# A change to a kernel

A Trainium2 kernel in raw Bass. Each change is traced through the code before it is run; then its result is given, and at the end why.

## The inputs

From the reference program:

~~~python
D_MODEL = 1024
BATCH = 1
SEQ = 256
DEPTH = 2
N_MEM = 256
EPS = 1e-6
Q_BLOCK = 128
FFN_DIM = 2816
A_HEADS = 4
A_Q_LORA = 384
A_KV_LORA = 256
A_NOPE = 128
A_ROPE = 64
A_V = 128
ROPE_BASE = 10000.0
B_HEADS = 4
B_HEAD_DIM = 128
B_WIDTH = B_HEADS * B_HEAD_DIM
B_CONV = 4
B_CHUNK = 128
C_HEADS = 8
C_Q_LORA = 384
C_KV_LORA = 256
C_NOPE = 128
C_V = 128
IDX_HEADS = 8
IDX_DIM = 64
TOPK_MAX = 256
X_HEADS = 4
X_HEAD_DIM = 128
AB_IN = A_Q_LORA + A_KV_LORA + A_ROPE + 3 * B_WIDTH
AB_SPLITS = (A_Q_LORA, A_Q_LORA + A_KV_LORA, A_Q_LORA + A_KV_LORA + A_ROPE,
             A_Q_LORA + A_KV_LORA + A_ROPE + B_WIDTH, A_Q_LORA + A_KV_LORA + A_ROPE + 2 * B_WIDTH)
AB_MIX = A_HEADS * A_V + B_WIDTH
C_IN = C_Q_LORA + C_KV_LORA + IDX_HEADS * IDX_DIM + IDX_DIM + IDX_HEADS
C_SPLITS = (C_Q_LORA, C_Q_LORA + C_KV_LORA, C_Q_LORA + C_KV_LORA + IDX_HEADS * IDX_DIM,
            C_Q_LORA + C_KV_LORA + IDX_HEADS * IDX_DIM + IDX_DIM)
N_EVEN = (DEPTH + 1) // 2
~~~

The reference program's inputs, by name, type and shape:

~~~text
x: float32 [1, 256, 1024]
mem: float32 [1, 256, 1024]
positions: int32 [1, 256]
norm_g: float32 [2, 8, 1024]
mem_norm_g: float32 [2, 1024]
ffn_w_gate: float32 [2, 2, 1024, 2816]
ffn_w_up: float32 [2, 2, 1024, 2816]
ffn_w_down: float32 [2, 2, 2816, 1024]
xa_wq: float32 [2, 1024, 512]
xa_wk: float32 [2, 1024, 512]
xa_wv: float32 [2, 1024, 512]
xa_wo: float32 [2, 512, 1024]
ab_w_in: float32 [1, 1024, 2240]
ab_w_out: float32 [1, 1024, 1024]
mla_cq_g: float32 [1, 384]
mla_ckv_g: float32 [1, 256]
mla_w_uq: float32 [1, 384, 768]
mla_w_ukv: float32 [1, 256, 1024]
ml_conv_w: float32 [1, 4, 512]
ml_conv_b: float32 [1, 512]
ml_wq: float32 [1, 4, 128, 128]
ml_wk: float32 [1, 4, 128, 128]
ml_w_gates: float32 [1, 1536, 8]
ml_b_gates: float32 [1, 8]
ml_gn_g: float32 [1, 512]
ml_skip: float32 [1, 512]
c_w_in: float32 [1, 1024, 1224]
c_w_out: float32 [1, 1024, 1024]
c_cq_g: float32 [1, 384]
c_ckv_g: float32 [1, 256]
c_w_uq: float32 [1, 384, 1024]
c_w_uk: float32 [1, 8, 256, 128]
c_w_uv: float32 [1, 8, 256, 128]
~~~

## The kernel

This version passes the check below. Parts that the changes do not touch are left out, as marked.

~~~python
import numpy as np
import concourse.bass as bass
from concourse import mybir
from contextlib import ExitStack
F32, F32R, I32 = mybir.dt.float32, mybir.dt.float32r, mybir.dt.int32
ALU, ACT, AX = mybir.AluOpType, mybir.ActivationFunctionType, mybir.AxisListType
P = 128
TOK, D, L = 256, 1024, 2
NT, KT = TOK // P, D // P
FF = 2816
PAIRS = FF // (2 * P)
EPS = 1e-6
# ... lines 13 to 19 left out
SUBS = 4 * L
# ... lines 21 to 29 left out
def weight_chunks(A):
# ... lines 31 to 33 left out
    def add(name, *parts, split=True, down=False):
        out.append((name, parts, split, down))
    def fill(s):
# ... lines 37 to 90 left out
UNITS = [("mla", t, i) for t in range(NT) for i in range(2)]
# ... lines 92 to 97 left out
XA_FILL = [["xv0.0", "xv0.1"], ["xv1.1"]]
# ... lines 99 to 103 left out
def bank_uses():
    out = []
    def fill(s):
# ... lines 107 to 113 left out
    def cross(l, s):
        u = units_of(f"xa{l}")
        fill(s)
        xv = XA_FILL[l]
# ... lines 118 to 144 left out
FFNS = {0: 0, 3: 1, 4: 2, 7: 3}
RAW_INPUT = (0, 2, 3, 4, 5, 6, 7)
# ... lines 147 to 151 left out
def build(nc, A, out):
    ctx = ExitStack()
    with ctx:
        def sb(name, shape, dt=F32):
            return ctx.enter_context(nc.sbuf_tensor(name, shape, dt))
        def sem(name):
            return ctx.enter_context(nc.semaphore(name))
# ... lines 159 to 168 left out
        QT = sb("QT", [P, 8, TOK])
# ... lines 170 to 200 left out
        NN = len(NORMS)
        ss = sb("ss", [P, NN, NT, 2])
        part = sb("part", [P, NN, NT])
        eps_in = sb("eps_in", [P, SUBS, NT])
        ms = sb("ms", [P, NN, NT])
        rstd = sb("rstd", [P, NN, NT])
# ... lines 207 to 215 left out
        psum = ctx.enter_context(nc.psum_tensor("psum", [P, 8, 512], F32))
        y = psum[:, 0:4, :].rearrange("p (t a) n -> p t (a n)", t=NT)
        xn = QT[:, :, :].rearrange("p a b -> p (a b)").rearrange("p (t n) -> p t n", t=NT)
        stage = KTs[:, :, :].rearrange("p a b -> p (a b)").rearrange("p (t n) -> p t n", t=NT)
# ... lines 220 to 237 left out
        mqT, mkT = QT[:, 4:8, :], KTs[:, 4:8, :]
# ... lines 239 to 257 left out
        C = {c[0]: n for n, c in enumerate(chunks)}
        n_split, n_down, seen_s, seen_d = [], [], 0, 1
        for _, _, split, down in chunks:
            seen_s, seen_d = seen_s + split, seen_d + down
            n_split.append(seen_s)
            n_down.append(seen_d)
# ... lines 264 to 267 left out
        squares, total = {}, 0
        for n in NORMS:
            total += 2 if n[:4] == "post" else 1
            squares[n] = total
# ... lines 272 to 275 left out
        down_done = sem("down_done")
# ... lines 277 to 279 left out
        rdiag_done, rbc_full, rbc_done = sem("rdiag_done"), sem("rbc_full"), sem("rbc_done")
        g_hi_done, g_lo_done = sem("g_hi_done"), sem("g_lo_done")
        square_done = [sem(f"square_done{t}") for t in range(NT)]
        rstd_done = [sem(f"rstd_done{t}") for t in range(NT)]
        xn_done = [sem(f"xn_done{t}") for t in range(NT)]
# ... lines 285 to 290 stand in the diff
        stage_done = sem("stage_done")
        mem_split = sem("mem_split")
        mem_hi_done = sem("mem_hi_done")
        mem_full = sem("mem_full")
        max_done, exp_done, prob_done = sem("max_done"), sem("exp_done"), sem("prob_done")
# ... lines 296 to 315 left out
        out_done = sem("out_done")
        PEEL, TURN = 1, 4
        TURNS = (PAIRS - PEEL - 2) // TURN
        assert PEEL + TURN * TURNS + 2 == PAIRS and 2 * TURN % BANKS == 0
        assert 3 * TURN % RING == 0 and 3 * TURN % RAWS == 0
        freed, count = {}, [0] * BANKS
        for n, name in enumerate(tickets):
            b = n % BANKS
            if name[0] in "GU":
                s, p = map(int, name[1:].split("."))
                v = FFNS[s] * PAIRS + p + 1
# ... lines 327 to 348 left out
        def used(c):
            name, _, _, down = chunks[c]
            if down:
                return down_done, n_down[c]
# ... lines 353 to 355 left out
        def gain(s, k):
            c = (s // 4 * 8 + 2 * (s % 4)) * KT + k
            return gcol[:, c:c + 1]
        CW, CB, GN, SK, CQ, CKV, CCQ, CCKV, MG = 0, 16, 20, 24, 28, 31, 33, 36, 38
        NP = MG + L * KT
        def mem_gain(name, k):
            c = MG + int(name[2]) * KT + k
            return pcol[:, c:c + 1]
        def query_scale(u):
# ... lines 365 to 370 stand in the diff
        @block.sync
        def _(sp):
            sp.dma_start(grow[:, :], A['norm_g'].rearrange("l j (k p) -> (l j k) p", p=P)).then_inc(gain_load, 16)
            for t in range(NT):
                sp.dma_start(x[:, t, :], A['x'][0, P * t:P * (t + 1), :]).then_inc(x_load[t], 16)
            def load_parameters():
                r = 0
                for name in ('ml_conv_w', 'ml_conv_b', 'ml_gn_g', 'ml_skip', 'mla_cq_g', 'mla_ckv_g', 'c_cq_g',
# ... lines 379 to 382 left out
                    sp.dma_start(prow[r:r + src.shape[0], :], src).then_inc(par_load, 16)
                    r += src.shape[0]
                assert r == NP
            def load(c, src=None, i=0):
                if n_split[c] > RAWS:
                    sp.wait_ge(split_lo, n_split[c] - RAWS + 3 * TURN * i)
# ... lines 389 to 392 left out
                for part in (chunks[c][1] if src is None else [src]):
                    n1 = n0 + part.shape[2]
                    sp.dma_start(dst[:, :, n0:n1], part).then_inc(raw_full[r], 16)
                    n0 = n1
            def load_resident(c):
                sp.wait_ge(*used(c - RING))
                n0 = 0
                for part in chunks[c][1]:
                    k, n = part.shape[1], part.shape[2]
                    sp.dma_start(w_raw[:, c % RING, n0:n0 + k * n].rearrange("p (k n) -> p k n", k=k), part)\
                        .then_inc(resident_full[chunks[c][0]], 16)
                    n0 += k * n
            def load_ffn(s):
# ... lines 406 to 409 left out
                for c in range(c0, c1):
                    load(c)
                    if c == 1:
                        sp.dma_start(stage, A['mem'][0].rearrange("(t p) n -> p t n", p=P)).then_inc(mem_load, 16)
                        load_parameters()
                with sp.Fori(0, TURNS) as i:
# ... lines 416 to 423 left out
                for c in range(c1 + 3 * TURN * TURNS, c0 + 3 * PAIRS):
                    load(c)
            c = 0
            while c < len(chunks):
                if chunks[c][0][0] == "G":
                    load_ffn(int(chunks[c][0][1:].split(".")[0]))
                    c += 3 * PAIRS
                else:
                    name = chunks[c][0]
                    if chunks[c][2]:
                        load(c)
                    elif name != "cb":
                        load_resident(c)
# ... lines 437 to 446 stand in the diff
            def link(ins):
                done[0] += 1
                ins.then_inc(pool_chain, 1)
                pool.wait_ge(pool_chain, done[0])
            def load_gain(s):
                row = A['norm_g'][s // 4, 2 * (s % 4) + 1:2 * (s % 4) + 2, :]
                pool.dma_start(gain_row[:, :], row.to_broadcast([P, D])).then_inc(gain_full, 16)
            link(pool.memset(ident[:, :], 0.0))
            link(pool.affine_select(out=ident[:, :], in_=ident[:, :], compare_op=ALU.not_equal, fill=1.0, base=0,
                                    pattern=[[-1, P]], channel_multiplier=1))
            pool.memset(minus_half[:, :], -0.5).then_inc(const_done, 1)
            def rms(name, t):
                n = norm_no[name]
                post = name[:4] == "post"
                sub = int(name[-1]) if name[-1].isdigit() else None
                f = 4.0 if post and sub in FFNS else float(HD) if name[:3] == "pre" and sub in CROSSES else 1.0
                eps = (eps_in[:, sub, t:t + 1] if post and sub in FFNS
                       else eps_in[:, 5, t:t + 1] if name in ("ccq", "cckv") else f * EPS)
                f /= NORM_WIDTH.get(name, D)
                if post:
                    pool.wait_ge(square_done[t], squares[name] - 1)
                    link(pool.tensor_scalar(part[:, n, t:t + 1], ss[:, n, t, 0:1], f, eps, ALU.mult, ALU.add))
                    eps = part[:, n, t:t + 1]
                pool.wait_ge(square_done[t], squares[name])
                link(pool.tensor_scalar(ms[:, n, t:t + 1], ss[:, n, t, post:post + 1], f, eps, ALU.mult, ALU.add))
                pool.tensor_tensor(rstd[:, n, t:t + 1], ms[:, n, t:t + 1], minus_half[:, 0:1], ALU.pow)\
                    .then_inc(rstd_done[t], 1)
                if name[:3] == "pre" and (sub in FFNS or sub == 5):
                    link(pool.tensor_scalar(eps_in[:, sub, t:t + 1], ms[:, n, t:t + 1],
                                            (4.0 if sub in FFNS else 1.0) * EPS, 0.0, ALU.mult, ALU.add))
# ... lines 477 to 492 left out
            pool.affine_select(out=upper[:, :], in_=ones[:, :], compare_op=ALU.is_ge, fill=0.0, base=0,
                               pattern=[[1, P]], channel_multiplier=-1)
            for t in range(NT):
                pool.affine_select(out=cmask[:, t, :], in_=cmask[:, t, :], compare_op=ALU.is_ge, fill=NEG,
# ... lines 497 to 499 left out
            for s in range(SUBS):
# ... lines 501 to 508 left out
                if s + 1 in RAW_INPUT:
                    for t in range(NT):
                        rms(f"post{s}", t)
                    for t in range(NT):
                        rms(f"pre{s + 1}", t)
                else:
                    for t in range(NT):
                        rms(f"post{s}", t)
                        if s + 1 < SUBS:
                            rms(f"pre{s + 1}", t)
                if s + 1 < SUBS:
                    for t in range(NT):
                        pool.wait_ge(x_done[t], s + 1)
                    load_gain(s + 1)
        @block.tensor
        def _(pe):
# ... lines 525 to 535 left out
            def ready(name):
                pe.wait_ge(*freed[name])
# ... lines 538 to 547 left out
            def input_ready(s, t, half):
                pe.wait_ge(input_done[t], 2 * s + half + 1)
            def feature_terms(o, hi, lo, a_hi, a_lo, j, gate=None):
                for k in range(KT):
# ... lines 552 to 557 left out
                    last = nc.tensor.matmul(o, wl, a_hi[:, k, :], start=False, stop=(k == KT - 1))
                return last
            def token_terms(o, hi, lo, a_hi, a_lo, t, gate=None):
                for k in range(KT):
# ... lines 562 to 566 left out
                    last = nc.tensor.matmul(o, al, hi[:, k, :], start=False, stop=(k == KT - 1))
# ... lines 568 to 582 left out
            def fill(s, half, out_=None):
# ... lines 584 to 586 left out
                if half == 0:
                    pe.wait_ge(mem_split, 4)
                    out_ = take(name)
                hi, lo = weights(C[name])
                terms = feature_terms if name[1] == "k" else token_terms
                last = terms(out_[:, TOK * half:TOK * (half + 1)], hi, lo, m_hi, m_lo, half)
                if half:
                    filled(name, last)
                return out_
# ... lines 596 to 602 stand in the diff
            def mixer_begin(s, names):
                out_ = fill(s, 0)
                if s not in RAW_INPUT:
                    input_transposes(s, 0)
                fill(s, 1, out_)
                outs = []
                for t in range(NT):
                    for n, name in enumerate(names):
# ... lines 611 to 617 left out
                        elif n == 0:
                            input_transposes(s, 1)
            def down_half(c, t, half, a_hi, a_lo, first, final):
                hi, lo = weights(c)
                for k in range(2):
                    ah, al = a_hi[:, k, P * t:P * (t + 1)], a_lo[:, k, P * t:P * (t + 1)]
                    for a, w in ((ah, hi), (ah, lo), (al, hi)):
                        last = nc.tensor.matmul(
                            psum[:, 2 * t + half, :], a, w[:, k, 512 * half:512 * (half + 1)],
                            start=(first and k == 0 and a is ah and w is hi),
                            stop=(final and k == 1 and a is al))
                return last
            def down_tile(c, t, a_hi, a_lo, first, final, i=0):
                hi, lo = weights(c, i)
                for k in range(2):
                    ah, al = a_hi[:, k, P * t:P * (t + 1)], a_lo[:, k, P * t:P * (t + 1)]
                    for a, w in ((ah, hi), (ah, lo), (al, hi)):
                        for half in range(2):
                            last = nc.tensor.matmul(
                                psum[:, 2 * t + half, :], a, w[:, k, 512 * half:512 * (half + 1)],
                                start=(first and k == 0 and a is ah and w is hi),
                                stop=(final and k == 1 and a is al))
                return last
            def down(c, a_hi, a_lo, first, i=0):
                for t in range(NT):
                    last = down_tile(c, t, a_hi, a_lo, first, False, i)
                last.then_inc(down_done, 1)
            def last_downs_0(pair, first=False, ready=None):
                for n, (c, a_hi, a_lo) in enumerate(pair[:-1]):
                    down_tile(c, 0, a_hi, a_lo, first and n == 0, False)
                if ready:
# ... lines 649 to 659 stand in the diff
                            last.then_inc(down_done, 1)
                        elif final:
                            last.then_inc(y1_half, 1)
            def transposes(name, tiles):
                out_ = take(name)
                for n, tile in enumerate(tiles):
                    last = nc.tensor.transpose(out_[:, P * n:P * (n + 1)], tile, ident[:, :])
                filled(name, last)
            def input_transposes(s, t):
# ... lines 669 to 679 stand in the diff
                    if k % 4 == 3:
                        ins.then_inc(turned[t], 1)
            def ffn(s):
                base = FFNS[s] * PAIRS
                def act_ready(p, i=0):
                    pe.wait_ge(g_lo_done, base + p + 1 + TURN * i)
                def triple(p, i=0):
# ... lines 687 to 694 left out
                    down(C[f"D{s}.{p}"], g_hi[:, p % 2], g_lo[:, p % 2], p == 0, i)
                def row_factors():
                    for t in range(NT):
                        pe.wait_ge(rdiag_done, NT * FFNS[s] + t + 1)
# ... lines 699 to 705 left out
                def memory_transposes():
                    for t in range(NT):
                        pe.wait_ge(xn_done[t], 1)
                    for k in range(KT):
                        for t in range(NT):
                            a = TOK * (k % 2) + P * t
                            last = nc.tensor.transpose(psum[:, k // 2, a:a + P], stage[:, t, P * k:P * (k + 1)],
# ... lines 713 to 727 left out
                p = PAIRS - 1
                feature_major(f"G{s}.{p}", h_hi, h_lo)
                feature_major(f"U{s}.{p}", h_hi, h_lo)
                pair = [(C[f"D{s}.{q}"], g_hi[:, q % 2], g_lo[:, q % 2]) for q in (p - 1, p)]
                act_ready(p - 1)
                last_downs_0(pair, ready=lambda: act_ready(p))
                last_downs_1(pair, s)
            def down_rows(name, i, first=False):
                down(C[f"{name}.{i}"], h_hi[:, 2 * i:2 * i + 2], h_lo[:, 2 * i:2 * i + 2], first)
            def last_rows(name, n):
                return [(C[f"{name}.{i}"], h_hi[:, 2 * i:2 * i + 2], h_lo[:, 2 * i:2 * i + 2]) for i in (n - 2, n - 1)]
            def scores(u):
                kind, t, pair = UNITS[u]
# ... lines 741 to 744 left out
                for j in range(2):
                    h = 2 * pair + j
                    o = out_[:, TOK * j:TOK * j + n]
                    rot = kind == "mla"
                    last = nc.tensor.matmul(o, QT[:, h, P * t:P * (t + 1)], keys[:, h, 0:n], start=True, stop=not rot)
                    if rot:
                        last = nc.tensor.matmul(o, qrT[:, pair, P * t:P * (t + 1)], krT[:, j, 0:n],
# ... lines 752 to 757 left out
            def values(u):
                kind, t, pair = UNITS[u]
                ready(f"pT{u}")
                out_ = take(f"pv{u}")
                n = key_tiles(u)
                for j in range(2):
                    h = 2 * pair + j
# ... lines 765 to 769 left out
                filled(f"pv{u}", last)
# ... lines 771 to 776 left out
            def cross(l, s, out_=None):
                u0, u1, u2, u3 = units_of(f"xa{l}")
                begin(s, out_)
                feature_major(f"xq{l}.0", h_hi, h_lo, gate=s)
                feature_major(f"xq{l}.1", h_hi, h_lo)
                ready(f"xq{l}.0")
                scores(u0)
                ready(f"xq{l}.1")
                scores(u1)
                xv = XA_FILL[l]
                token_major(xv[0], m_hi, m_lo)
                scores(u2)
                prob_transposes(u0)
                for name in xv[1:]:
                    token_major(name, m_hi, m_lo)
                prob_transposes(u1)
                scores(u3)
                ready(f"xv{l}.0")
                ready(f"xv{l}.1")
# ... lines 796 to 809 stand in the diff
            pe.wait_ge(gain_load, 16)
            out_ = take("gains")
            filled("gains", nc.tensor.transpose(out_[:, 0:P], grow[:, :], ident[:, :]))
            ffn(0)
            mixer_begin(1, ["ab.0", "ab.1"])
# ... lines 815 to 824 left out
            ready("cqT.0")
            ready("cqT.1")
            for i in range(2):
                w = resident(f"uq.{i}")
                hw = HD + ROPE
                up(f"uqn.{i}", [(slice(TOK * j, TOK * (j + 1)),
# ... lines 831 to 833 left out
                up(f"uqr.{i}", [(slice(P * t, P * (t + 1)),
                                       [(tile(latT[:, k, :], t), rope_w[:, k]) for k in range(3)])
                                      for t in range(NT)])
            ready("ckvT")
            w = resident("ukv")
            for i in range(2):
                up(f"kT.{i}", [(slice(TOK * j, TOK * (j + 1)),
# ... lines 841 to 843 left out
            for t in range(NT):
                up(f"v.{t}", [(slice(0, 512), [(tile(latT[:, 3 + k, :], t), v_w[:, k]) for k in range(2)])])
# ... lines 846 to 851 left out
            for i in range(2):
                up(f"mq.{i}", [(slice(TOK * j, TOK * (j + 1)), [(w[:, 2 * i + j, :], xcT[:, 2 * i + j, :])])
                               for j in range(2)])
            w = resident("mwk")
            for i in range(2):
                up(f"mk.{i}", [(slice(TOK * j, TOK * (j + 1)), [(w[:, 2 * i + j, :], xcT[:, 2 * i + j, :])])
                               for j in range(2)])
            ready("vm.0")
            ready("vm.1")
            for i in range(2):
                transposes(f"vmT.{i}", [vaug[:, t, 2 * i + j, 0:HD] for j in range(2) for t in range(NT)])
            for name in ("uqn.0", "uqn.1", "kT.0", "kT.1", "rT.0", "rT.1"):
                ready(name)
            scores(0)
            scores(1)
            for name in ("mq.0", "mq.1", "mk.0", "mk.1", "vmT.0", "vmT.1"):
                ready(name)
            pe.wait_ge(gates_load, 32)
            feats = [a[:, h, :] for a in (mqT, mkT, vmT) for h in range(4)]
            up("gT", [(slice(0, TOK), [(w_gates[:, k, :], f) for k, f in enumerate(feats)])], rows=8)
            up("ktok", [(slice(HD * h, HD * (h + 1)), [(xcT[:, h, 0:P], w[:, h, :])]) for h in range(4)])
            ready("gT")
# ... lines 874 to 882 left out
            up("cum", [(slice(0, 4), [(upper[:, :], lf[:, 0, :])]), (slice(4, 8), [(upper[:, :], lf[:, 1, :])]),
                       (slice(8, 12), [(ones[:, :], lf[:, 0, :])])])
            scores(2)
            scores(3)
            for t in range(NT):
                pe.wait_ge(diag_done, t + 1)
                up(f"arow.{t}", [(slice(0, 512), [(ones[:, :], dga[:, t].rearrange("p h n -> p (h n)"))])])
            feature_major("og.1", h_hi, h_lo)
            ready("v.0")
            ready("v.1")
            values(0)
            values(1)
            for t in range(NT):
                up(f"S.{t}", [(slice(P * h, P * (h + 1)), [(tile(mqT[:, h, :], t), tile(mkT[:, h, :], t))])
# ... lines 897 to 900 left out
            for i in range(2):
                up(f"state.{i}", [(slice(256 * j, 256 * j + HD + 1),
# ... lines 903 to 908 left out
            ready("state.0")
            ready("state.1")
            for i in range(2):
                up(f"qc.{i}", [(slice(256 * j, 256 * j + HD + 1),
                                [(mqT[:, 2 * i + j, P:2 * P], state[:, 2 * i + j, :])]) for j in range(2)])
            def numerators(t):
                ready(f"scT.{t}")
                for i in range(2):
                    up(f"num{t}.{i}", [(slice(256 * j, 256 * j + HD + 1),
# ... lines 918 to 921 left out
            ready("pv3")
            down_rows("abo", 0, True)
            down_rows("abo", 1)
# ... lines 925 to 970 left out
            def sparse_values(n):
                for t in range(n // 4 + 1):
                    ready(f"cuv.{n % 4 // 2}.{t}")
                values(us[n])
            def output_rows(i, t):
                ready(f"pv{us[4 * t + i]}")
                last = down_tile(C[f"co.{i}"], t, h_hi[:, 2 * i:2 * i + 2], h_lo[:, 2 * i:2 * i + 2], i == 0, i == 3)
                if t == 1:
                    last.then_inc(down_done, 1)
                elif i == 3:
                    last.then_inc(y0_full, 1)
            relevance(0, 0)
            relevance(0, 1)
            ready("ccqT.0")
            ready("ccqT.1")
# ... lines 986 to 988 left out
            ready("cckvT")
# ... lines 990 to 1018 left out
            output_rows(0, 0)
            prob_transposes(us[4])
            sparse_scores(6)
            output_rows(1, 0)
# ... lines 1023 to 1025 left out
            output_rows(2, 0)
            sparse_values(5)
            prob_transposes(us[6])
            output_rows(3, 0)
            sparse_values(6)
            prob_transposes(us[7])
            output_rows(0, 1)
            output_rows(1, 1)
            sparse_values(7)
            ready(f"pv{us[6]}")
            ready(f"pv{us[7]}")
            last_downs_1(last_rows("co", 4), 5)
# ... lines 1038 to 1041 left out
        def _(act):
# ... lines 1043 to 1048 left out
            def hi_half(c, i=0):
# ... lines 1050 to 1052 left out
                if not isinstance(i, int) and name[0] == "G":
                    act.wait_ge(down_done, n_down[c + 2] - 2 + TURN * i)
                elif c >= RING:
                    s, v = used(c - RING)
                    act.wait_ge(s, v + (0 if s is down_done else 2 * TURN // BANKS) * i)
                if name[:2] in ("xk", "xv"):
                    for j in range(KT):
                        o = slice(n * j, n * (j + 1))
# ... lines 1061 to 1066 left out
            def split_to(c):
                while nxt[0] <= min(c, len(chunks) - 1):
                    if chunks[nxt[0]][2]:
                        hi_half(nxt[0])
                    nxt[0] += 1
            def evacuate(name, dst, src=None, func=ACT.Copy, scale=1.0):
                act.wait_ge(*full(name))
                nc.scalar.activation(dst, bank(name) if src is None else src, func, scale=scale)\
                    .then_inc(freed[name][0], 1)
            def square(name, t, src, half=0):
                before = squares[name] - (2 if half == 0 and name[:4] == "post" else 1)
                if before:
                    act.wait_ge(square_done[t], before)
                n = norm_no[name]
                nc.scalar.activation(junk[:, t, 0:src.shape[-1]], src, ACT.Square, accum_out=ss[:, n, t, half:half + 1])\
                    .then_inc(square_done[t], 1)
            def input_hi(s, t, halves=(0, 1)):
                for k in [4 * half + j for half in halves for j in range(4)]:
                    if k % 4 == 0:
                        act.wait_ge(turned[t], 2 * s + k // 4 + 1)
                    ins = nc.scalar.activation(h_hi[:, k, P * t:P * (t + 1)], y[:, t, P * k:P * (k + 1)], ACT.Copy,
                                               scale=gain(s, k))
# ... lines 1089 to 1100 stand in the diff
                split_to(last + 1)
                if s not in CROSSES and s != 5:
                    square_half(s, last, 0, 0)
                    square_half(s, last, 0, 1)
                if s + 1 == SUBS:
                    square_half(s, last, 1, 0)
                    square_half(s, last, 1, 1)
                elif s + 1 not in RAW_INPUT:
                    act.wait_ge(x_done[0], s + 1)
                    square(f"pre{s + 1}", 0, x[:, 0, :])
                    square_half(s, last, 1, 0)
                    square_half(s, last, 1, 1)
                    split_to(last + 1 + fill)
                    input_hi(s + 1, 0, [0])
                    split_to(last + 2 + fill)
                    act.wait_ge(x_done[1], s + 1)
                    square(f"pre{s + 1}", 1, x[:, 1, :])
                    input_hi(s + 1, 0, [1])
                    if fill:
# ... lines 1120 to 1138 stand in the diff
                        evacuate_memory(FILL[s + 1])
            def ffn(s):
                c0, base = C[f"G{s}.0"], FFNS[s] * PAIRS
                def silu(p, i=0):
                    act.wait_ge(scaled_done, base + p + 1 + TURN * i)
# ... lines 1144 to 1163 left out
                act.wait_ge(rbc_full, FFNS[s] + 1)
# ... lines 1165 to 1174 left out
                p = PAIRS - 1
                triple(p - 1)
                nxt[0] = c0 + 3 * PAIRS - 1
                silu(p)
                split_to(c0 + 3 * PAIRS)
                act_hi(p)
                boundary(s, C[f"D{s}.{p}"])
# ... lines 1182 to 1196 left out
            def prob_copy(u):
                n = key_tiles(u)
                src = bank(f"pT{u}")[:, 0:TOK * n]
                if n == 1:
                    evacuate(f"pT{u}", pT[:, u % 2, :, 0, :], src.rearrange("p (h n) -> p h n", h=2))
                else:
                    evacuate(f"pT{u}", pT[:, u % 2].rearrange("p h k n -> p (h k n)"), src)
            def output_hi(u):
                kind, t, pair = UNITS[u]
                act.wait_ge(*full(f"pv{u}"))
                nc.scalar.activation(h_hi[:, 2 * pair:2 * pair + 2, P * t:P * (t + 1)],
                                     bank(f"pv{u}")[:, 0:2 * P].rearrange("p (h n) -> p h n", h=2), ACT.Copy)\
                    .then_inc(o_hi_done, 1)
            def evacuate_memory(name):
                i = int(name[-1])
                if name[:2] == "xk":
                    evacuate(name, XK[:, 2 * i:2 * i + 2, :].rearrange("p h n -> p (h n)"))
                else:
# ... lines 1215 to 1228 stand in the diff
                split_to(C[f"xo{l}.1"])
                for name in xv[1:]:
                    evacuate_memory(name)
                prob_copy(u1)
                output_hi(u0)
                output_hi(u1)
                exps(u3)
                split_to(C[f"xo{l}.1"] + 1)
# ... lines 1237 to 1246 stand in the diff
            input_hi(0, 0)
            input_hi(0, 1)
            split_to(0)
            split_to(1)
            for t in range(NT):
                act.wait_ge(x_load[t], 16)
                square("pre0", t, x[:, t, :])
            split_to(2)
            act.wait_ge(mem_load, 16)
            for t in range(NT):
                square("m", t, stage[:, t, :])
# ... lines 1258 to 1272 left out
            for t in range(NT):
                square("cq", t, lat[:, t, 0:QL])
            act.wait_ge(*freed["ab.2"])
            for t in range(NT):
                square("ckv", t, lat[:, t, QL:QL + KVL])
            for i in range(2):
                split_to(C[f"xm.{i}"] + 2)
                evacuate(f"xm.{i}", xmT[:, 2 * i:2 * i + 2, 3:3 + TOK],
                         bank(f"xm.{i}").rearrange("p (h n) -> p h n", h=2))
            for i in range(2):
                split_to(C[f"vm.{i}"] + 2)
                evacuate(f"vm.{i}", vaug[:, :, 2 * i:2 * i + 2, 0:HD],
# ... lines 1285 to 1295 left out
            for i in range(2):
                evacuate(f"uqn.{i}", QT[:, 2 * i:2 * i + 2, :].rearrange("p h n -> p (h n)"))
# ... lines 1298 to 1302 left out
            for i in range(2):
                evacuate(f"kT.{i}", KTs[:, 2 * i:2 * i + 2, :].rearrange("p h n -> p (h n)"))
            for t in range(NT):
                evacuate(f"v.{t}", V[:, 0, t, :])
            evacuate("rT.0", qrT[:, :, :].rearrange("p h n -> p (h n)"))
            evacuate("rT.1", krT[:, :, :].rearrange("p h n -> p (h n)"))
            for n, dst in (("mq", mqT), ("mk", mkT)):
                for i in range(2):
                    evacuate(f"{n}.{i}", dst[:, 2 * i:2 * i + 2, :].rearrange("p h n -> p (h n)"))
            for i in range(2):
                evacuate(f"vmT.{i}", vmT[:, 2 * i:2 * i + 2, :].rearrange("p h n -> p (h n)"))
# ... lines 1314 to 1316 left out
            evacuate("gT", gT, bank("gT")[0:8, 0:TOK])
            evacuate("ktok", ktok.rearrange("p h n -> p (h n)"))
# ... lines 1319 to 1324 left out
            def output_gate(i):
                evacuate(f"og.{i}", ogT[:, 2 * i:2 * i + 2, :].rearrange("p h n -> p (h n)"))
            split_to(C["abo.0"])
# ... lines 1328 to 1330 left out
            split_to(C["abo.1"])
            for t in range(NT):
# ... lines 1333 to 1335 left out
                if t == 0:
                    output_gate(1)
                    output_hi(0)
                    output_hi(1)
# ... lines 1340 to 1343 left out
            for i in range(2):
                evacuate(f"state.{i}", state[:, 2 * i:2 * i + 2, :],
                         bank(f"state.{i}").rearrange("p (h n) -> p h n", h=2)[:, :, 0:HD + 1])
            output_hi(2)
            output_hi(3)
            for t in range(NT):
                evacuate(f"scT.{t}", scT[:, t].rearrange("p h n -> p (h n)"))
# ... lines 1351 to 1360 left out
            split_to(C["abo.3"])
# ... lines 1362 to 1456 left out
        def mlstm_and_mla(dve, link, split_to, row_max, normalise, output_lo):
# ... lines 1458 to 1495 left out
            for t in range(NT):
# ... lines 1497 to 1501 left out
                nc.vector.tensor_tensor(Dm[:, t], row, tri, ALU.add).then_inc(freed[name][0], 1)
# ... lines 1503 to 1519 left out
            link(nc.vector.tensor_tensor(ex[:, 1, :].rearrange("p (t n) -> p t n", t=NT), bc, mj, ALU.add))
# ... lines 1521 to 1535 left out
            split_to(C["abo.1"])
            for t in range(NT):
                for i in range(2):
# ... lines 1539 to 1544 left out
                    else:
                        dve.wait_ge(*freed[f"qc.{i}"])
                        nc.vector.tensor_tensor(dst, src, qcs[:, 2 * i:2 * i + 2, :], ALU.add)\
# ... lines 1548 to 1560 left out
            link(nc.vector.tensor_reduce(mean, hh, AX.X, ALU.add))
# ... lines 1562 to 1564 left out
            link(nc.vector.tensor_reduce(sm[:, 22, :], sq, AX.X, ALU.add))
            nc.vector.tensor_scalar(sm[:, 14, :], sm[:, 22, :], 1.0 / HD, EPS, ALU.mult, ALU.add).then_inc(var_done, 1)
            split_to(C["abo.2"])
# ... lines 1568 to 1570 left out
            for i in range(2):
                name = f"hnT.{i}"
                dve.wait_ge(*full(name))
                for j in range(2):
                    h = 2 * i + j
                    ins = nc.vector.scalar_tensor_tensor(otmp[:, h, :], bank(name)[:, TOK * j:TOK * (j + 1)],
                                                         pcol[:, GN + h:GN + h + 1], xcT[:, h, :], ALU.mult, ALU.add)
# ... lines 1578 to 1588 left out
            split_to(C["abo.3"])
        output_counts = [0]
        @block.vector
        def _(dve):
# ... lines 1593 to 1598 left out
            def lo_half(c, i=0):
# ... lines 1600 to 1602 left out
                if name[:2] in ("xk", "xv"):
                    for j in range(KT):
                        o = slice(n * j, n * (j + 1))
# ... lines 1606 to 1612 left out
            def split_to(c):
                while nxt[0] <= min(c, len(chunks) - 1):
                    if chunks[nxt[0]][2]:
                        lo_half(nxt[0])
                    nxt[0] += 1
            def scale_rows(name, t, src, dst):
                n = norm_no[name]
                dve.wait_ge(rstd_done[t], n + 1)
                return nc.vector.tensor_scalar(dst, src, rstd[:, n, t:t + 1], None, ALU.mult)
            def input_lo(s, t, halves=(0, 1)):
                for k in [4 * half + j for half in halves for j in range(4)]:
                    if k % 4 == 0:
                        dve.wait_ge(h_hi_done, 4 * s + 2 * t + k // 4 + 1)
                    o = (slice(None), k, slice(P * t, P * (t + 1)))
                    ins = nc.vector.scalar_tensor_tensor(h_lo[o], y[:, t, P * k:P * (k + 1)], gain(s, k),
                                                         h_hi[o].bitcast(F32), ALU.mult, ALU.subtract)
                    if k % 4 == 3:
                        ins.then_inc(input_done[t], 1)
            def input_rows(s, t):
                scale_rows(f"pre{s}", t, x[:, t, :], xn[:, t, :]).then_inc(xn_done[t], 1)
# ... lines 1633 to 1639 stand in the diff
            def residual(s, t):
# ... lines 1641 to 1648 stand in the diff
                split_to(last + 1)
                if s not in CROSSES and s != 5:
                    gained(s, 0)
                residual(s, 0)
                if s + 1 == SUBS:
                    gained(s, 1)
                    residual(s, 1)
                elif s + 1 not in RAW_INPUT:
                    input_rows(s + 1, 0)
                    gained(s, 1)
                    residual(s, 1)
                    split_to(last + 1 + fill)
                    input_lo(s + 1, 0, [0])
                    input_rows(s + 1, 1)
                    input_lo(s + 1, 0, [1])
# ... lines 1664 to 1673 stand in the diff
                    residual(s, 1)
# ... lines 1675 to 1681 stand in the diff
                n = norm_no[f"pre{s}"]
                for t in range(NT):
                    dve.wait_ge(rstd_done[t], n + 1)
                    nc.vector.tensor_scalar(rdiag[:, P * t:P * (t + 1)], ident[:, :], rstd[:, n, t:t + 1], None,
                                            ALU.mult).then_inc(rdiag_done, 1)
            def ffn(s):
                c0, base = C[f"G{s}.0"], FFNS[s] * PAIRS
# ... lines 1689 to 1721 left out
                dve.wait_ge(rbc_done, FFNS[s] + 1)
# ... lines 1723 to 1727 left out
                p = PAIRS - 1
                triple(p - 1)
                nxt[0] = c0 + 3 * PAIRS - 1
# ... lines 1731 to 1734 left out
                boundary(s, C[f"D{s}.{p}"])
            def mem_lo():
                for b in range(4):
                    dve.wait_ge(mem_hi_done, b + 1)
                    o = (slice(None), slice(2 * b, 2 * b + 2), slice(None))
# ... lines 1740 to 1742 left out
            def row_max(u):
                kind, t, pair = UNITS[u]
# ... lines 1745 to 1747 left out
                if kind[:2] == "xa":
                    link(nc.vector.tensor_reduce(einv[:, u, :], b, AX.X, ALU.max))
                    dve.wait_ge(rstd_done[t], norm_no[f"pre{CROSSES[int(kind[2])]}"] + 1)
# ... lines 1751 to 1756 left out
                nc.vector.scalar_tensor_tensor(s_sb[:, u % 2, :, 0:w], b[:, :, 0:w], scale, m, ALU.mult, ALU.add)\
# ... lines 1758 to 1773 left out
            def output_lo(u):
                kind, t, pair = UNITS[u]
                output_counts[0] += 1
                dve.wait_ge(o_hi_done, output_counts[0])
                o = (slice(None), slice(2 * pair, 2 * pair + 2), slice(P * t, P * (t + 1)))
                nc.vector.tensor_tensor(h_lo[o], bank(f"pv{u}")[:, 0:2 * P].rearrange("p (h n) -> p h n", h=2),
                                        h_hi[o].bitcast(F32), ALU.subtract).then_inc(freed[f"pv{u}"][0], 1)
# ... lines 1781 to 1792 stand in the diff
                output_lo(u0)
                output_lo(u1)
# ... lines 1795 to 1803 stand in the diff
            input_lo(0, 1)
            split_to(0)
            split_to(1)
            split_to(2)
            for t in range(NT):
                scale_rows("m", t, stage[:, t, :], stage[:, t, :]).then_inc(xn_done[t], 1)
# ... lines 1810 to 1819 left out
            for part in TWO_PI:
                link(nc.vector.scalar_tensor_tensor(a0, a1, -part, a0, ALU.mult, ALU.add))
            link(nc.vector.tensor_scalar(a0, a0, 0.5, None, ALU.mult))
            link(nc.vector.scalar_tensor_tensor(a1, a0, -1.0, a0, ALU.mult, ALU.min))
            nc.vector.tensor_scalar(a1, a1, float(np.pi / 2), None, ALU.add).then_inc(sin_args, 1)
# ... lines 1825 to 1830 left out
            link(nc.vector.tensor_scalar(cos[:, :, :], cos[:, :, :], 1.0, None, ALU.add))
# ... lines 1832 to 1838 left out
            for i in range(2):
                dve.wait_ge(*freed[f"xm.{i}"])
                for h in (2 * i, 2 * i + 1):
                    link(nc.vector.tensor_scalar(ogT[:, h, :], xmT[:, h, 0:TOK], pcol[:, CW + h:CW + h + 1],
                                                 pcol[:, CB + h:CB + h + 1], ALU.mult, ALU.add))
                    for j in range(1, 4):
                        c = CW + 4 * j + h
                        ins = nc.vector.scalar_tensor_tensor(ogT[:, h, :], xmT[:, h, j:j + TOK], pcol[:, c:c + 1],
                                                             ogT[:, h, :], ALU.mult, ALU.add)
# ... lines 1848 to 1860 left out
            link(nc.vector.tensor_tensor(rout[:, :, 0:5, HALF:ROPE], rout[:, :, 0:5, HALF:ROPE], rtmp[:, 1], ALU.add))
# ... lines 1862 to 1864 left out
            boundary(1, C["abo.3"])
# ... lines 1866 to 1875 left out
            for t in range(NT):
                dve.wait_ge(rstd_done[t], n + 1)
                for o in (0, 192):
                    nc.vector.tensor_scalar(kk2[:, t, o:o + 64], b[:, t, 184:248], rstd[:, n, t:t + 1], None, ALU.mult)
# ... lines 1880 to 1888 left out
            def relevance(t):
                w = P * (t + 1)
                for i in range(4):
                    n = 4 * t + i
                    dve.wait_ge(*freed[f"rel{t}.{i}"])
                    for j in range(2):
                        acc = cmask[:, t, 0:w] if (i, j) == (0, 0) else score[:, t, 0:w]
                        ins = nc.vector.scalar_tensor_tensor(score[:, t, 0:w], rel[:, n % 2, j, 0:w],
                                                             iw[:, t, 2 * i + j:2 * i + j + 1], acc, ALU.mult, ALU.add)
# ... lines 1898 to 1906 left out
            def top_mask(t):
                o = (slice(None), t, slice(0, P * (t + 1)))
                link(nc.vector.tensor_scalar(dmask[o], score[o], 0.5 * TAKEN, NEG, ALU.is_gt, ALU.mult))
                link(nc.vector.tensor_tensor(dmask[o], dmask[o], cmask[o], ALU.add))
# ... lines 1911 to 1913 left out
            split_to(C["co.0"])
# ... lines 1915 to 1962 left out
~~~

## The check

Each version is built for the chip and then run in the instruction-level simulator with its race detector on. The run must end, and the outputs must be finite and agree with the reference within bounds. A version can fail by a data race, a semaphore race, a deadlock, NaN or inf, wrong values, a read of memory that it has not written, or a refusal by the build. The simulator fills memory that was never written with NaN and refuses most reads of bytes that still belong to an earlier tile.

## Change 1, to the kernel above

~~~diff
--- before.py
+++ after.py
@@ -285,6 +285,7 @@
         y0_full, y1_half = sem("y0_full"), sem("y1_half")
         h_hi_done = sem("h_hi_done")
         x_done = [sem(f"x_done{t}") for t in range(NT)]
+        x1_half = sem("x1_half")
         gain_full = sem("gain_full")
         turned = [sem(f"turned{t}") for t in range(NT)]
         input_done = [sem(f"input_done{t}") for t in range(NT)]
@@ -365,6 +366,10 @@
             kind, t, _ = UNITS[u]
             n = norm_no[f"pre{CROSSES[int(kind[2])]}"]
             return rstd[:, n, t:t + 1]
+        LAST = {s: C[f"D{s}.{PAIRS - 1}"] for s in FFNS}
+        LAST.update({1: C["abo.3"], 2: C["xo0.1"], 5: C["co.3"], 6: C["xo1.1"]})
+        def output_rows(s, t, half):
+            return (y0_full, s + 1) if t == 0 else (down_done, n_down[LAST[s]]) if half else (y1_half, s + 1)
         def later(pair, step, i):
             return pair[0], pair[1] + step * i
         block = ctx.enter_context(nc.Block())
@@ -437,10 +442,13 @@
                     if name == "co.0":
                         load_resident(C["cb"])
                     c += 1
-            for t in range(NT):
-                sp.wait_ge(x_done[t], SUBS)
-                sp.dma_start(out[0, P * t:P * (t + 1), :], x[:, t, :]).then_inc(out_done, 16)
-            sp.wait_ge(out_done, 16 * NT)
+            sp.wait_ge(x_done[0], SUBS)
+            sp.dma_start(out[0, 0:P, :], x[:, 0, :]).then_inc(out_done, 16)
+            sp.wait_ge(x1_half, SUBS)
+            sp.dma_start(out[0, P:2 * P, 0:512], x[:, 1, 0:512]).then_inc(out_done, 16)
+            sp.wait_ge(x_done[1], SUBS)
+            sp.dma_start(out[0, P:2 * P, 512:D], x[:, 1, 512:D]).then_inc(out_done, 16)
+            sp.wait_ge(out_done, 16 * 3)
         @block.gpsimd
         def _(pool):
             done = [0]
@@ -596,7 +604,7 @@
             def begin(s, out_=None):
                 if out_ is None:
                     out_ = fill(s, 0)
-                if s == 0:
+                if s in (0, 7):
                     input_transposes(s, 0)
                 input_transposes(s, 1)
                 fill(s, 1, out_)
@@ -649,11 +657,13 @@
                     ready()
                 c, a_hi, a_lo = pair[-1]
                 down_tile(c, 0, a_hi, a_lo, first and len(pair) == 1, True).then_inc(y0_full, 1)
-            def last_downs_1(pair, s, first=False):
+            def last_downs_1(pair, s, first=False, ready=None):
                 for half in range(2):
                     for n, (c, a_hi, a_lo) in enumerate(pair):
                         final = n == len(pair) - 1
-                        if half and final and s + 1 in RAW_INPUT:
+                        if final and not half and ready:
+                            ready()
+                        if half and final and s + 1 in RAW_INPUT and s != 6:
                             input_transposes(s + 1, 0)
                         last = down_half(c, 1, half, a_hi, a_lo, first and n == 0, final)
                         if half:
@@ -669,11 +679,13 @@
                 if s not in RAW_INPUT:
                     pe.wait_ge(xn_done[t], 2)
                 elif s:
-                    pe.wait_ge(x_done[t], s)
+                    pe.wait_ge(*((x1_half, s) if t else (x_done[t], s)))
                 else:
                     pe.wait_ge(x_load[t], 16)
                 src = x if s in RAW_INPUT else xn
                 for k in range(KT):
+                    if t and s and k == KT // 2 and s in RAW_INPUT:
+                        pe.wait_ge(x_done[t], s)
                     ins = nc.tensor.transpose(y[:, t, P * k:P * (k + 1)], src[:, t, P * k:P * (k + 1)], ident[:, :])
                     if (s, t, k) == (0, 0, 0):
                         ins.then_inc(down_done, 1)
@@ -796,14 +808,14 @@
                 values(u0)
                 values(u1)
                 pair = last_rows(f"xo{l}", 2)
-                ready(f"pv{u1}")
-                last_downs_0(pair, True)
+                ready(f"pv{u0}")
+                last_downs_0(pair, True, ready=lambda: ready(f"pv{u1}"))
                 prob_transposes(u2)
                 prob_transposes(u3)
                 values(u2)
                 values(u3)
-                ready(f"pv{u3}")
-                last_downs_1(pair, s, True)
+                ready(f"pv{u2}")
+                last_downs_1(pair, s, True, ready=lambda: ready(f"pv{u3}"))
             def tile(a, t):
                 return a[:, P * t:P * (t + 1)]
             pe.wait_ge(const_done, 1)
@@ -1089,12 +1101,7 @@
                     if k % 4 == 3:
                         ins.then_inc(h_hi_done, 1)
             def square_half(s, last, t, half):
-                if t == 0:
-                    act.wait_ge(y0_full, s + 1)
-                elif half == 0:
-                    act.wait_ge(y1_half, s + 1)
-                else:
-                    act.wait_ge(down_done, n_down[last])
+                act.wait_ge(*output_rows(s, t, half))
                 square(f"post{s}", t, y[:, t, 512 * half:512 * (half + 1)], half)
             def boundary(s, last):
                 fill = s + 1 in FILL
@@ -1120,19 +1127,25 @@
                         evacuate_memory(FILL[s + 1])
                     input_hi(s + 1, 1)
                 else:
-                    if fill:
+                    if fill or s == 6:
                         split_to(last + 2)
                     square_half(s, last, 1, 0)
+                    if s == 6:
+                        square_half(s, last, 1, 1)
                     input_hi(s + 1, 0, [0])
                     if s + 1 in MIXERS:
                         input_hi(s + 1, 0, [1])
                         square_half(s, last, 1, 1)
                         split_to(last + 2)
                     else:
-                        square_half(s, last, 1, 1)
+                        if s != 6:
+                            square_half(s, last, 1, 1)
                         input_hi(s + 1, 0, [1])
-                    square(f"pre{s + 1}", 0, x[:, 0, :])
+                    if s != 6:
+                        square(f"pre{s + 1}", 0, x[:, 0, :])
                     input_hi(s + 1, 1)
+                    if s == 6:
+                        square(f"pre{s + 1}", 0, x[:, 0, :])
                     split_to(last + 2 + fill)
                     square(f"pre{s + 1}", 1, x[:, 1, :])
                     if fill:
@@ -1215,14 +1228,14 @@
                     evacuate(name, XV[:, :, 256 * i:256 * (i + 1)], bank(name).rearrange("p (t n) -> p t n", t=NT))
             def cross(l, s):
                 u0, u1, u2, u3 = units_of(f"xa{l}")
-                split_to(C[XA_FILL[l][0]])
-                for i in range(2):
-                    evacuate(f"xq{l}.{i}", QT[:, 2 * i:2 * i + 2, :].rearrange("p h n -> p (h n)"))
+                xv = XA_FILL[l]
+                split_to(C[xv[0]])
+                evacuate(f"xq{l}.0", QT[:, 0:2, :].rearrange("p h n -> p (h n)"))
+                split_to(C[xv[0]] + 1)
+                evacuate(f"xq{l}.1", QT[:, 2:4, :].rearrange("p h n -> p (h n)"))
                 exps(u0)
                 exps(u1)
-                split_to(C[XA_FILL[l][-1]])
-                split_to(C[f"xo{l}.0"])
-                xv = XA_FILL[l]
+                split_to(C[xv[0]] + 2)
                 evacuate_memory(xv[0])
                 prob_copy(u0)
                 exps(u2)
@@ -1237,10 +1250,10 @@
                 prob_copy(u2)
                 prob_copy(u3)
                 last = C[f"xo{l}.1"]
+                output_hi(u2)
+                output_hi(u3)
                 square_half(s, last, 0, 0)
                 square_half(s, last, 0, 1)
-                output_hi(u2)
-                output_hi(u3)
                 boundary(s, last)
             evacuate("gains", gcol[:, :], bank("gains")[:, 0:P])
             act.wait_ge(*freed["gains"])
@@ -1633,7 +1646,7 @@
             def gained(s, t, halves=(0, 1)):
                 for half in halves:
                     o = slice(512 * half, 512 * (half + 1))
-                    dve.wait_ge(square_done[t], squares[f"post{s}"] - 1 + half)
+                    dve.wait_ge(*output_rows(s, t, half))
                     dve.wait_ge(gain_full, 16 * (s + 1))
                     nc.vector.tensor_tensor(stage[:, t, o], y[:, t, o], gain_row[:, o], ALU.mult)\
                         .then_inc(stage_done, 1)
@@ -1641,8 +1654,13 @@
                 n = norm_no[f"post{s}"]
                 dve.wait_ge(stage_done, 2 * (NT * s + t + 1))
                 dve.wait_ge(rstd_done[t], n + 1)
-                nc.vector.scalar_tensor_tensor(x[:, t, :], stage[:, t, :], rstd[:, n, t:t + 1],
-                                               x[:, t, :], ALU.mult, ALU.add).then_inc(x_done[t], 1)
+                for half in range(2) if t else ():
+                    o = slice(512 * half, 512 * (half + 1))
+                    nc.vector.scalar_tensor_tensor(x[:, t, o], stage[:, t, o], rstd[:, n, t:t + 1], x[:, t, o],
+                                                   ALU.mult, ALU.add).then_inc(x_done[t] if half else x1_half, 1)
+                if t == 0:
+                    nc.vector.scalar_tensor_tensor(x[:, t, :], stage[:, t, :], rstd[:, n, t:t + 1],
+                                                   x[:, t, :], ALU.mult, ALU.add).then_inc(x_done[t], 1)
                 dve.wait_ge(x_done[t], s + 1)
             def boundary(s, last):
                 fill = s + 1 in FILL
@@ -1664,10 +1682,11 @@
                     split_to(last + 2 + fill)
                     input_lo(s + 1, 1)
                 else:
-                    if fill:
+                    if fill or s == 6:
                         split_to(last + 2)
                     gained(s, 1, [0])
-                    input_lo(s + 1, 0, [0])
+                    if s != 6:
+                        input_lo(s + 1, 0, [0])
                     if s + 1 in MIXERS:
                         input_lo(s + 1, 0, [1])
                     gained(s, 1, [1])
@@ -1675,7 +1694,7 @@
                     if s + 1 in MIXERS:
                         split_to(last + 2)
                     else:
-                        input_lo(s + 1, 0, [1])
+                        input_lo(s + 1, 0, [0, 1] if s == 6 else [1])
                     input_lo(s + 1, 1)
                     split_to(last + 2 + fill)
             def row_scale(s):
@@ -1781,12 +1800,12 @@
             def cross(l, s):
                 u0, u1, u2, u3 = units_of(f"xa{l}")
                 split_to(C[XA_FILL[l][0]])
+                split_to(C[XA_FILL[l][0]] + 1)
                 row_max(u0)
                 row_max(u1)
                 normalise(u0)
                 normalise(u1)
-                split_to(C[XA_FILL[l][-1]])
-                split_to(C[f"xo{l}.0"])
+                split_to(C[XA_FILL[l][0]] + 2)
                 row_max(u2)
                 normalise(u2)
                 split_to(C[f"xo{l}.1"])
@@ -1795,9 +1814,9 @@
                 row_max(u3)
                 normalise(u3)
                 split_to(C[f"xo{l}.1"] + 1)
-                gained(s, 0)
                 output_lo(u2)
                 output_lo(u3)
+                gained(s, 0)
                 boundary(s, C[f"xo{l}.1"])
             dve.wait_ge(*freed["gains"])
             input_lo(0, 0)
~~~

### Trace

1. The hunks, in order.
- A semaphore `x1_half` is added.
- `LAST` and an outer `output_rows(s, t, half)` map a y half to `y0_full`, `y1_half` or `down_done`.
- The output goes out in three DMAs, with a final wait for 48.
- `begin` transposes t=0 for s=7 as well.
- `last_downs_1` gains `ready` and skips the early transposes at s=6.
- `input_transposes` waits on `x1_half`, then on `x_done[1]` at k=4.
- PE `cross` splits its waits on pv banks.
- ACT: `square_half` uses the helper, `boundary` is reordered for s=6, and `cross` moves weight splits and `output_hi`.
- DVE: `gained` drops its wait on `square_done`, and `residual` writes x[:,1] in two halves.
- DVE: `boundary` is reordered for s=6, and `cross` moves its splits and `gained`.

2. Does the name `output_rows` collide? PE defines its own two-argument `output_rows(i, t)` inside its function, and only that function sees it. ACT and DVE see the outer one. `LAST` has keys 0, 3, 4, 7 from `FFNS` plus 1, 2, 5, 6, so all eight are present, and its chunks match the `boundary` calls printed for D, abo.3 and xo. The names close.

3. `x1_half` is raised once per s by the first half of `residual(s, 1)`, giving 1 to 8. PE waits for s, which means the residual of s-1. At s=1 the input is not raw, so that wait is not taken; at s=3 the value is 3, after residuals 0, 1, 2. The first four transposes read x[:,1,0:512], and k=4 waits `x_done[1]` ≥ s before 512:1024. Both halves wait for both `stage_done` counts and for `rstd_done`, so both squares have ended before y banks 2 and 3 are overwritten.

4. Output: `x1_half` ≥ 8 covers columns 0:512 and `x_done[1]` ≥ 8 covers the rest. Three DMAs give 48. Only the full total is waited for, so mixed increments do no harm.

5. Deadlock at s=6? PE finishes all halves without transposes in the middle. ACT takes `split_to(last + 2)`, both t=1 squares, then `input_hi(7, 0)`. DVE takes the split, both `gained`, `residual(6, 1)`, then `input_lo(7, 0)` and `(7, 1)`. Pool needs squares post6 for t=0 and t=1, which ACT gives before it waits on `turned`. PE in `begin(7)` waits `x_done[0]` ≥ 7, then `x1_half` ≥ 7, and both come before DVE's first `input_lo(7)`. No cycle appears. The pre7 squares come after `input_hi(7, 1)`, which needs `turned[1]` of both halves, so x[:,1] is complete; x[:,0] is complete too.

6. Is h_hi overwritten early at s=7? `input_hi(7, 0)` follows transposes issued behind every down of s=6, and matmuls complete in program order. That closes it.

7. Cross splits. With l=1, `C[xv[0]] + 2` passes xv1.1 and probably reaches xo1.1; the chunk list itself is left out. With a ring of 3 or 4, the slot for +1 was last used by xq.0 or an earlier chunk, and for +2 by xq.1 or earlier. ACT evacuates xq.0 before the +1 split and xq.1 before the +2 split. DVE splits follow ACT. `RING` is not printed, but nothing printed forms a cycle.

8. PE downs in `cross`: chunk xo.0 reads rows 0:2, written from pv u0, and xo.1 reads rows 2:4 from u1. `ready(pv u0)` stands first and the `ready` callback for u1 precedes the last `down_tile`. For t=1, u2 is awaited first and u3 before the final chunk of half 0; half 1 comes later in PE order. Data is complete. `output_hi(u2/u3)` and `output_lo` now precede square and `gained`, which PE's waits do not oppose.

9. Now `gained`. Before, `dve.wait_ge(square_done[t], squares[f"post{s}"] - 1 + half)` let DVE read `y[:, t, o]` only after ACT's square of that same half. Now both engines wait on the same thing: for s=0, t=0, both on `y0_full` ≥ 1; for t=1, both on `y1_half` ≥ 1 and then on `down_done` at one value. The data DVE reads is complete, so values are not in doubt.

10. Does another line order the two reads? y[:, 0, 0:512] is bank 0, 128 partitions. ACT issues `activation(junk, y..., Square)` on it; DVE issues `tensor_tensor(stage, y..., gain_row)` on it. Besides the helper, `gained` waits only for `gain_full` ≥ 16(s+1). That comes from Pool's DMA after x_done of the previous sublayer, long before, and carries nothing from ACT's square. `residual` waits on `rstd_done` but stands after `gained`. At s=0 the sequence is `split_to(last + 1)` on both, then square and gained: the lo split waits for a hi split, which precedes the square. So the two reads of bank 0 are unordered, with no wait either way. The same holds for banks 1, 2 and 3 at later trips and at s=7.

11. Is a read beside a read harmful? The Trainium skill's PSUM page states that ScalarE and VectorE on one bank and quadrant at once raise `PSUM_COLLISION`, reads against reads included, and that colliding readers mostly get wrong data. Elsewhere in the printed code the two engines take turns: `input_lo` waits `h_hi_done` per bank, and `output_lo` waits `o_hi_done`. The removed wait was what made them take turns here.

12. Other writes: `stage` shares `KTs`, whose key reads by PE precede `y0_full` in PE order, so removing the ACT link exposes no write there. `ss` and `part` are untouched.

13. Weighing: semaphores, waits and values close. The one finding is ACT and DVE reading one y bank with nothing between them, at every sublayer from s=0. The forecast is a PSUM bank conflict. What remains in doubt is whether the check counts two reads of one bank; if it does not, the version should pass.

Verdict before the run: it fails with a data race (chance of passing: 42 in 100).

### Result

The version failed with a data race.

~~~text
PsumBankConflict: PSUM bank conflict (core 0): DVE READ(psum) and the earlier Activation READ(psum) both use PSUM bank 0, partitions 0-31, and nothing orders them: the earlier instruction is Activation instruction #93 and engine DVE is only synchronized with Activation instructions through #92.
Prior Instruction I-7427 : ACT Activation wait:S[square_done0]>=2 out=[dt.float32@V_set:[[2048, 128], [1, 512]], dt.float32@ss_set+8:[[84, 128], [1, 1]]] in=[dt.float32@psum_set:[[4096, 128], [1, 512]], 0, 1, 0] func=ActivationFunctionType.Square  update:S[square_done0]++1
Current Instruction I-8834 : DVE TensorTensor wait:S[gain_full]>=16 out=[dt.float32@KTs_set:[[2048, 128], [1, 512]]] in=[dt.float32@psum_set:[[4096, 128], [1, 512]], dt.float32@gain_row_set:[[1024, 128], [1, 512]]] op=AluOpType.mult  update:S[stage_done]++1
~~~

## Trying a fix

Steps 9 to 11 found this. Activation #93, I-7427, squares bank 0 and raises `square_done0`; DVE I-8834 is `gained`, waiting only on `gain_full`>=16, synchronized through #92. The repair must make each DVE read follow ACT's square of the same half, as the `square_done[t]` wait did.

~~~diff
--- before.py
+++ after.py
@@ -1647,5 +1647,5 @@
                 for half in halves:
                     o = slice(512 * half, 512 * (half + 1))
-                    dve.wait_ge(*output_rows(s, t, half))
+                    dve.wait_ge(square_done[t], squares[f"post{s}"] - 1 + half)
                     dve.wait_ge(gain_full, 16 * (s + 1))
                     nc.vector.tensor_tensor(stage[:, t, o], y[:, t, o], gain_row[:, o], ALU.mult)\
~~~

ACT issues its square only after `output_rows`, so the `square_done[t]` wait orders DVE behind PE and ACT in all four y banks. At s=6 both squares for t=1 come before `input_hi(7, 0)`, and in `cross` both engines place `output_hi` or `output_lo` first, so no cycle appears. Counts per half are unchanged. The remaining risk is a second fault in the weight splits or split residual, which rest partly on left-out lines. Chance of passing: 83 in 100.

The patched version passed the check.

The patched version passed, so the bank 0 conflict is closed and the rest of the change passes with it, though no hunk was tested alone and nothing was run on a chip. The patch cures the fault and gives up only `gained` starting beside the square. The cause's "waiting only on `gain_full`>=16" is false of `gained`: `dve.wait_ge(*output_rows(s, t, half))` stands before it. Its "must" is too strong, since either order would separate the reads.

## Why change 1 failed

The rule behind it stands on the Trainium skill's PSUM page: two engines on one bank and quadrant at once conflict, reads against reads included; the message reports such a pair because nothing orders the two reads. Before the change, `squares[f"post{s}"] - 1 + half` was the count that ACT's square of the same half reaches, so DVE started on each bank only after ACT had finished with it. The page says that colliding readers mostly get wrong data, so the results on a chip could be wrong; no run here shows it on a chip.

The trace in hindsight. The forecast reached the real cause. Steps 9 and 10 decided it, and step 11 supplied the rule. Steps 9 and 11 hold. Step 10 holds in its finding, but its account of `gain_full` is false of s=0: no sublayer comes before it, and the first `load_gain` call is not among the printed lines. Step 7 rested on the left-out chunk list and the unprinted `RING`, and its "a ring of 3 or 4" was a guess. Step 12 also leaned on left-out lines for s=5. The message settles the doubt of step 13: the check does count two reads of one bank. The patched version, with only this wait restored, passes, so the simulator found no fault in the other edits on its schedule, the split `x1_half`, the s=6 order and the `cross` changes among them.

To carry over. When a wait on another engine's completion is replaced by a wait on the producer of a PSUM tile, check whether the old wait also kept accesses by two different engines to one bank and quadrant, reads included, from overlapping.
